# A change to a kernel

A Trainium2 kernel in Tile. Each change is traced through the code before it is run; then its result is given, and at the end why.

## The inputs

From the reference program:

~~~python
D_MODEL = 1024
BATCH = 1
SEQ = 512
DEPTH = 1
ATTN_GROUPS = ((128, 1), (512, 4), (2048, 16))
N_ATTN_GROUPS = len(ATTN_GROUPS)
HEADS_PER_GROUP = 6
ATTN_HEADS = N_ATTN_GROUPS * HEADS_PER_GROUP
HEAD_DIM = 64
ATTN_WIDTH = ATTN_HEADS * HEAD_DIM
ATTN_OUT_WIDTH = HEADS_PER_GROUP * HEAD_DIM
REL_BUCKETS = 32
REL_MAX_DISTANCE = 2048
POOL_WINDOWS = (2, 4, 8, 16)
POOL_WIDTH = D_MODEL
POOL_GROUP = POOL_WIDTH // len(POOL_WINDOWS)
SSD_INNER = D_MODEL
SSD_HEAD_DIM = 64
SSD_HEADS = SSD_INNER // SSD_HEAD_DIM
SSD_GROUPS = 2
SSD_STATE = 128
SSD_CONV = 4
SSD_CHUNK = 128
SSD_XBC = SSD_INNER + 2 * SSD_GROUPS * SSD_STATE
D_FF = 2816
FFN_CONV = 3
N_BRANCH = 3
NORM_EPS = 1e-6
IN_SPLIT_SIZES = (ATTN_WIDTH, ATTN_WIDTH, ATTN_WIDTH, POOL_WIDTH, SSD_INNER, SSD_XBC, SSD_HEADS, N_BRANCH * D_MODEL)
IN_WIDTH = sum(IN_SPLIT_SIZES)
kernel_name = "hybrid_gated_dilattn_pool_ssd_trunk"
~~~

The reference program's inputs, by name, type and shape:

~~~text
x: float32 [1, 512, 1024]
rel_bias: float32 [32, 18]
ln1_g: float32 [1, 1024]
w_in: float32 [1, 1024, 10128]
b_gate: float32 [1, 3072]
w_a: float32 [1, 384, 1024]
pool_w: float32 [1, 4, 256, 256]
pool_scale: float32 [1, 1024]
w_b: float32 [1, 1024, 1024]
ssd_conv_w: float32 [1, 4, 1536]
ssd_conv_b: float32 [1, 1536]
ssd_dt_bias: float32 [1, 16]
ssd_a_log: float32 [1, 16]
ssd_d: float32 [1, 16]
ssd_norm_w: float32 [1, 1024]
w_c: float32 [1, 1024, 1024]
w_o: float32 [1, 1024, 1024]
ln2_g: float32 [1, 1024]
ffn_w_up: float32 [1, 1024, 5632]
ffn_conv_w: float32 [1, 3, 5632]
ffn_conv_b: float32 [1, 5632]
ffn_w_down: float32 [1, 2816, 1024]
final_g: float32 [1024]
~~~

## The kernel

This version passes the check below. Parts that the changes do not touch are left out, as marked.

~~~python
import math
from contextlib import ExitStack
import numpy as np
import concourse.bass as bass
import concourse.tile as tile
from concourse import mybir
from concourse._compat import with_exitstack
F32 = mybir.dt.float32
F32R = mybir.dt.float32r
AF = mybir.ActivationFunctionType
OP = mybir.AluOpType
AX = mybir.AxisListType
P = 128
S = 512
D = 1024
KD = D // P
EPS = 1e-6
HEADS = 6
DH = 64
AW = 1152
GROUPS = ((128, 1), (512, 4), (2048, 16))
BUCKETS = 32
MAXDIST = 2048
NEG = -1e30
SH = 16
DFF = 2816
KF = DFF // P
C_Q, C_K, C_V = 0, AW, 2 * AW
C_POOL = 3 * AW
C_Z = C_POOL + D
C_XBC = C_Z + D
C_DT = C_XBC + 1536
C_GATE = C_DT + SH
R_OFF = (0, 384, 640)
R_LEN = (384, 256, 256)
R_ALL = 896
STEPS = (1, 1, 4)
def _bucket(dist):
    half = BUCKETS // 2
    if dist < half:
        return dist
    large = half + int(math.log(dist / half) / math.log(MAXDIST / half) * (BUCKETS - half))
    return min(large, BUCKETS - 1)
def _constants():
    eye = np.eye(P, dtype=np.float32)
    flip = np.ascontiguousarray(eye[::-1])
    tri = np.triu(np.ones((P, P), np.float32))
    hot = np.zeros((BUCKETS + 1, R_ALL), np.float32)
    for (window, dil), off, n, zero, step in zip(GROUPS, R_OFF, R_LEN, (255, 127, 127), STEPS):
        for j in range(n):
            rel = (zero - j) // step
            if (zero - j) % step == 0 and 0 <= rel <= window // dil:
                hot[_bucket(rel * dil), off + j] = 1.0
            else:
                hot[BUCKETS, off + j] = NEG
    ramp = np.ones((4, 16), np.float32)
    for g in range(4):
        w = 2 << g
        for t in range(w):
            ramp[g, t] = w / (t + 1.0)
    return {"c_eye": eye, "c_flip": flip, "c_tri": tri, "c_hot": hot, "c_ramp": ramp}
class Job:
    def __init__(self, parts, k, c, body):
        self.parts, self.k, self.c, self.body = parts, k, c, body
        self.raw = self.split = None
@with_exitstack
def trunk(ctx: ExitStack, tc, out, x, rel_bias, ln1_g, w_in, b_gate, w_a, pool_w, pool_scale, w_b,
          ssd_conv_w, ssd_conv_b, ssd_dt_bias, ssd_a_log, ssd_d, ssd_norm_w, w_c, w_o, ln2_g,
          ffn_w_up, ffn_conv_w, ffn_conv_b, ffn_w_down, final_g, c_eye, c_flip, c_tri, c_hot, c_ramp):
    nc = tc.nc
    act, dve, pool, pe, sp = nc.scalar, nc.vector, nc.gpsimd, nc.tensor, nc.sync
    x, w_in, w_a, w_b, w_c, w_o = x[0], w_in[0], w_a[0], w_b[0], w_c[0], w_o[0]
    w_up, w_down = ffn_w_up[0], ffn_w_down[0]
    out = out[0]
    cpool = ctx.enter_context(tc.tile_pool(name="const", bufs=1))
    rows = ctx.enter_context(tc.tile_pool(name="rows", bufs=1))
    wraw = ctx.enter_context(tc.tile_pool(name="wraw", bufs=2))
    wspl = ctx.enter_context(tc.tile_pool(name="wspl", bufs=2))
    upool = ctx.enter_context(tc.tile_pool(name="upool", bufs=1))
    big = ctx.enter_context(tc.tile_pool(name="big", bufs=NBIG))
    alp = ctx.enter_context(tc.tile_pool(name="alp", bufs=3))
    tiny = ctx.enter_context(tc.tile_pool(name="tiny", bufs=8))
    psum = ctx.enter_context(tc.tile_pool(name="psum", bufs=4, space=bass.MemoryType.PSUM))
    dram = ctx.enter_context(tc.tile_pool(name="dram", bufs=1, space=bass.MemoryType.DRAM))
    if ORDERED:
        ctx.enter_context(tc.manual_schedule(engines=ORDERED))
    def T(name, dt=F32, shape=(P, S)):
        return big.tile(list(shape), dt, name=name, tag="t")
    def A(name):
        return alp.tile([P, S], F32, name=name, tag="al")
    def MM(name):
        return psum.tile([P, S], F32, name=name, tag="mm")
    def SM(name):
        return psum.tile([P, S], F32, name=name, tag="sm")
    def small(name, shape, dt=F32):
        return tiny.tile(list(shape), dt, name=name, tag="tiny")
    eye = cpool.tile([P, P], F32, name="eye")
    tri = cpool.tile([P, P], F32, name="tri")
    ones = cpool.tile([P, P], F32, name="ones")
    waiting, running = [], []
    def step():
        for it in list(running):
            try:
                next(it)
            except StopIteration:
                running.remove(it)
        if waiting:
            it = waiting.pop(0)
            running.append(it)
            try:
                next(it)
            except StopIteration:
                running.remove(it)
    def finish():
        while waiting or running:
            step()
    def fetch(job):
        raw = job.raw = wraw.tile([P, job.k, job.c], F32, name="raw", tag="raw")
        at = 0
        for src in job.parts:
            n = src.shape[-1]
            sp.dma_start(raw[:, :, at:at + n], src)
            at += n
    def split(job, cuts=1):
        k, c = job.k, job.c
        h = wspl.tile([P, k, c], F32R, name="wh", tag="wh")
        l = wspl.tile([P, k, c], F32R, name="wl", tag="wl")
        w = c // cuts
        for i in range(cuts):
            o = slice(i * w, (i + 1) * w)
            act.copy(h[:, :, o], job.raw[:, :, o])
            dve.tensor_sub(l[:, :, o], job.raw[:, :, o], h[:, :, o].bitcast(F32))
        job.split = h, l
    def wsrc(w, k0, k1, c0, c1):
        return w[k0 * P:k1 * P, c0:c1].rearrange("(k p) c -> p k c", p=P)
    def mm3(ps, wh, wl, xh, xl, ks, first=True, last=True, flip=False):
        n, total = 0, 3 * len(ks)
        for a, b in ((wh, xh), (wh, xl), (wl, xh)):
            for k in ks:
                l, r = (b(k), a(k)) if flip else (a(k), b(k))
                pe.matmul(ps, l, r, start=first and n == 0, stop=last and n == total - 1)
                n += 1
    def chunk_a(ps, ws, j, xh, xl, ks, lo=0, hi=S, k0=0):
        wh, wl = ws
        mm3(ps[:, lo:hi], lambda k: wh[:, k0 + k, j * P:(j + 1) * P],
            lambda k: wl[:, k0 + k, j * P:(j + 1) * P],
            lambda k: xh(k)[:, lo:hi], lambda k: xl(k)[:, lo:hi], ks)
    def jobs_a(w, c0, count, xh, xl, nk, evac, width=256):
        per = width // P
        for i in range(0, count, per):
            def body(ws, i=i):
                for j in range(per):
                    ps = MM("pa")
                    chunk_a(ps, ws, j, xh, xl, range(nk))
                    evac(i + j, ps)
                    step()
            yield Job([wsrc(w, 0, nk, c0 + i * P, c0 + i * P + width)], nk, width, body)
    def jobs_b(parts_of, c, xh, xl, nk, evac, kstep=4, mk=None, blocks=range(4), tail=0):
        acc = {}
        starts = list(range(0, nk, kstep))
        held = []
        def use(k0, k1, ws, tb):
            wh, wl = ws
            mm3(acc[tb][:, :c], lambda k: wh[:, k - k0, :], lambda k: wl[:, k - k0, :],
                lambda k: xh(k, tb), lambda k: xl(k, tb), range(k0, k1),
                k0 == 0, k1 == nk, flip=True)
        for n, k0 in enumerate(starts):
            k1 = min(nk, k0 + kstep)
            def body(ws, n=n, k0=k0, k1=k1):
                if n == 0:
                    for tb in blocks:
                        acc[tb] = (mk or MM)("pb")
                late = n >= len(starts) - tail
                if late:
                    held.append((k0, k1, ws))
                if late and n < len(starts) - 1:
                    return
                for tb in blocks:
                    for a in (held if late else [(k0, k1, ws)]):
                        use(*a, tb)
                    if k1 == nk:
                        evac(tb, acc[tb])
                    step()
            yield Job(parts_of(k0, k1), k1 - k0, c, body)
    def rstd_of(ss, cols, n):
        sq, v, r, t, r2 = (small(nme, [P, cols]) for nme in ("sq", "v", "r", "rt", "r2"))
        dve.tensor_scalar(v, ss, 1.0 / n, EPS, OP.mult, OP.add)
        act.activation(sq, v, AF.Sqrt)
        dve.reciprocal(r, sq)
        if cols == 1:
            dve.scalar_tensor_tensor(t, r, v, r, OP.mult, OP.mult)
        else:
            dve.tensor_mul(t, r, r)
            dve.tensor_mul(t, t, v)
        dve.tensor_scalar(t, t, -0.5, 1.5, OP.mult, OP.add)
        dve.tensor_mul(r2, t, r)
        return r2
    def squares(eng, src, ss):
        junk = T("junk")
        if eng is act:
            act.activation(junk, src, AF.Square, accum_out=ss)
        else:
            dve.scalar_tensor_tensor(junk, src, 1.0, src, OP.mult, OP.mult, accum_out=ss)
    def grow(src):
        g = rows.tile([P, D], F32, name="grow", tag="grow")
        sp.dma_start(g, src.partition_broadcast(P))
        return g
    def norm_to_T(halves, g, uh, ul, tb):
        ss = small("ss", [P, 2])
        squares(act, halves[0], ss[:, 0:1])
        squares(dve, halves[1], ss[:, 1:2])
        xg = T("xg")
        pool.tensor_tensor(xg, halves[1], g[:, S:], OP.mult)
        s1 = small("s1", [P, 1])
        dve.tensor_tensor(s1, ss[:, 0:1], ss[:, 1:2], OP.add)
        r = rstd_of(s1, 1, D)
        us = [T("u0"), T("u1")]
        dve.scalar_tensor_tensor(us[0], halves[0], r, g[:, :S], OP.mult, OP.mult)
        act.mul(us[1], xg, r)
        yield
        for h in range(2):
            ps = SM("uT")
            for j in range(4):
                pe.transpose(ps[:, j * P:(j + 1) * P], us[h][:, j * P:(j + 1) * P], eye)
            pv = ps.rearrange("p (j t) -> p j t", j=4)
            hh = uh[:, 4 * h:4 * h + 4, tb * P:(tb + 1) * P]
            act.copy(hh, pv)
            dve.tensor_sub(ul[:, 4 * h:4 * h + 4, tb * P:(tb + 1) * P], pv, hh.bitcast(F32))
    uh = upool.tile([P, KD, S], F32R, name="uh", tag="uh")
    ul = upool.tile([P, KD, S], F32R, name="ul", tag="ul")
    def uhk(k):
        return uh[:, k, :]
    def ulk(k):
        return ul[:, k, :]
    def columns(specs, name):
        total = sum(n for _, n in specs)
        r = T(name + "r")
        c = cpool.tile([P, total], F32, name=name)
        at, offs = 0, []
        for src, n in specs:
            sp.dma_start(r[at:at + n, :P], src)
            offs.append(at)
            at += n
        def turn():
            ps = SM(name + "p")
            pe.transpose(ps[:, :total], r[:total, :P], eye[:total, :total])
            dve.tensor_copy(c, ps[:, :total])
        return c, offs, turn
    bias = []
    def bias_rows():
# ... lines 251 to 254 left out
        rd = dram.tile([HEADS, R_ALL], F32, name="rdram")
        dve.memset(relb[:, :18], 1.0)
        sp.dma_start(relb[:BUCKETS, :18], rel_bias)
        sp.dma_start(hot[0][:BUCKETS + 1, :S], c_hot[:, :S])
        sp.dma_start(hot[1][:BUCKETS + 1, :R_ALL - S], c_hot[:, S:])
        sp.dma_start(fl[:, :P], c_flip)
        yield
        def part(tiles, lo, n):
            i = lo // S
            return tiles[i][:, lo - i * S:lo - i * S + n]
        ps_r = [SM("psr0"), SM("psr1")]
        for g, (off, n) in enumerate(zip(R_OFF, R_LEN)):
            lo = off
            while lo < off + n:
                m = min(off + n, (lo // S + 1) * S) - lo
                pe.matmul(part(ps_r, lo, m)[:HEADS], relb[:BUCKETS + 1, 6 * g:6 * g + 6],
                          part(hot, lo, m)[:BUCKETS + 1], start=True, stop=True)
                lo += m
        for i in range(2):
            m = (S, R_ALL - S)[i]
            dve.tensor_copy(rv[i][:HEADS, :m], ps_r[i][:HEADS, :m])
            sp.dma_start(rd[:, i * S:i * S + m], rv[i][:HEADS, :m])
        for i in range(6):
            b = T(f"b{i}")
            spans = ((0, 256, 0),) if i < 3 else ((1, P, 0), (2, P, 256))
            for g, width, at in spans:
                src = bass.AP(tensor=rd.tensor, offset=rd.offset + R_OFF[g] + 2 * (i % 3) * R_ALL,
                              ap=[[1, P], [R_ALL, 2], [1, width]])
# ... lines 283 to 291 left out
    def bias_of(g, h):
        if g == 0:
            return bias[h // 2][:, (h % 2) * 256:(h % 2) * 256 + 256]
        o = 256 * (g - 1) + (h % 2) * P
        return bias[3 + h // 2][:, o:o + P]
    def perm(ap, g):
        return ap if g == 0 else ap.rearrange("p (j r) -> p r j", r=4)
    def grouped(ap, g):
        return ap if g == 0 else ap.rearrange("p (r j) -> p r j", r=4)
    def vstat(u, k, g, b):
        return u[:, k, b * P:(b + 1) * P] if g == 0 else u[:, k, b:S:4]
    dtr = cpool.tile([P, 4, SH], F32, name="dtr")
    V, QK, OT, NM, LS = {}, {}, {}, {}, {}
    def v_jobs(g):
        extra = SH if g == 0 else 0
        def parts(k0, k1):
            c = C_V + 384 * g
            r = [wsrc(w_in, k0, k1, c, c + 384)]
            if extra:
                r.append(wsrc(w_in, k0, k1, C_DT, C_DT + SH))
            return r
        def evac(tb, ps):
            t = T(f"v{g}")
            (act.copy if tb % 2 else dve.tensor_copy)(t[:, :384], ps[:, :384])
            if extra:
                dve.tensor_copy(dtr[:, tb, :], ps[:, 384:400])
            V[g, tb] = t
        return jobs_b(parts, 384 + extra, lambda k, tb: vstat(uh, k, g, tb),
                      lambda k, tb: vstat(ul, k, g, tb), KD, evac)
    def qk_jobs(g):
        for i in range(3):
            def body(ws, i=i):
                for j, which in enumerate("qk"):
                    ps = MM("pqk")
                    chunk_a(ps, ws, j, uhk, ulk, range(KD))
                    t = T(f"{which}{g}")
                    if which == "q":
                        act.mul(grouped(t, g), perm(ps, g), 0.125)
                    else:
                        dve.tensor_copy(grouped(t, g), perm(ps, g))
                    QK[which, g, i] = t
                    step()
            cq, ck = C_Q + 384 * g + i * P, C_K + 384 * g + i * P
            yield Job([wsrc(w_in, 0, KD, cq, cq + P), wsrc(w_in, 0, KD, ck, ck + P)], KD, 256, body)
    def attend(g):
        nm = cpool.tile([P, 4, HEADS], F32, name=f"nm{g}")
        ls = cpool.tile([P, 4, HEADS], F32, name=f"ls{g}")
        if g == 0:
            banks = [[(1, 0, 2), (2, 1, 2)], [(3, 2, 2), (0, 0, 1)]]
        else:
            banks = [[(n, n, 1) for n in range(4)]]
        outs = {}
        def item(h, nb, bank):
            c, pb = h // 2, DH * (h % 2)
            q, k = QK["q", g, c], QK["k", g, c]
            b = bias_of(g, h)
            ps = SM("ps")
            off, spans = 0, []
            for n, kb, w in bank:
                pe.matmul(ps[:, off:off + w * P], q[pb:pb + DH, n * P:(n + 1) * P],
                          k[pb:pb + DH, kb * P:(kb + w) * P], start=True, stop=True)
                spans.append((n, kb, w, off))
                off += w * P
            total = off
            sb, pr = T("sb"), T("pr")
            if g == 0 and total == 384:
                dve.tensor_tensor(sb[:, :256], ps[:, :256], b, OP.add)
                dve.tensor_tensor(sb[:, 256:384], ps[:, 256:384], b[:, P:], OP.add)
                for n, kb, w, off in spans:
                    dve.tensor_reduce(nm[:, n, h:h + 1], sb[:, off:off + w * P],
                                      AX.X, OP.max, negate=True)
            else:
                n = len(bank)
                dve.tensor_tensor(sb.rearrange("p (n c) -> p n c", n=n),
                                  ps.rearrange("p (n c) -> p n c", n=n),
                                  b.unsqueeze(1).to_broadcast([P, n, S // n]), OP.add)
                n0 = bank[0][0]
                dve.tensor_reduce(nm[:, n0:n0 + n, h], sb.rearrange("p (n c) -> p n c", n=n),
                                  AX.X, OP.max, negate=True)
            for n, kb, w, off in spans:
                act.activation(pr[:, off:off + w * P], sb[:, off:off + w * P], AF.Exp,
                               bias=nm[:, n, h:h + 1], accum_out=ls[:, n, h:h + 1])
            yield
            yield
            pt = SM("pt")
            for o in range(0, total, P):
                pe.transpose(pt[:, o:o + P], pr[:, o:o + P], eye)
            prt = T("prt")
            (act.copy if h % 2 else dve.tensor_copy)(prt[:, :total], pt[:, :total])
            yield
            if c not in outs:
                outs[c] = SM("po")
            po = outs[c]
            for n, kb, w, off in spans:
                for i in range(w):
                    pe.matmul(po[pb:pb + DH, n * P:(n + 1) * P],
                              V[g, kb + i][:, h * DH:(h + 1) * DH],
                              prt[:, off + i * P:off + (i + 1) * P], start=i == 0, stop=i == w - 1)
            if h % 2 and nb == len(banks) - 1:
                o = T(f"o{g}")
                (act.copy if c % 2 else dve.tensor_copy)(perm(o, g), grouped(po, g))
                OT[g, c] = o
        def stats():
            for src, store, nme in ((nm, NM, "nmT"), (ls, LS, "lsT")):
                ps = SM("pst")
                for n in range(4):
                    pe.transpose(ps[:HEADS, n * P:(n + 1) * P], src[:, n, :], eye)
                t = T(nme)
                dve.tensor_copy(perm(t[:HEADS], g), grouped(ps[:HEADS], g))
                store[g] = t
            return
            yield
        for h in range(HEADS):
            for nb, bank in enumerate(banks):
                waiting.append(item(h, nb, bank))
        waiting.append(stats())
    AO = []
    def combine():
# ... lines 410 to 426 left out
        wd = dram.tile([3, HEADS, S], F32, name="wd")
# ... lines 428 to 446 left out
    def split_o(c):
        ah, al = T("ah", F32R), T("al", F32R)
        act.copy(ah, OT[0, c])
        dve.tensor_sub(al, OT[0, c], ah.bitcast(F32))
        AO.append((ah, al))
    ramp = cpool.tile([P, 4, 16], F32, name="ramp")
    DP, YB = {}, {}
    def pool_evac(m, ps):
        g = m // 2
        w = 2 << g
        u = T("pu")
        act.copy(u, ps)
        cur, sh = u, 1
        while sh < w:
            nxt = T("psw")
            pool.tensor_tensor(nxt[:, sh:], cur[:, sh:], cur[:, :S - sh], OP.add)
            pool.tensor_copy(nxt[:, :sh], cur[:, :sh])
            cur, sh = nxt, sh * 2
        pool.tensor_tensor(cur[:, :w], cur[:, :w], ramp[:, g, :w], OP.mult)
        def later():
            yield
            d = T("pd")
            dve.scalar_tensor_tensor(d, cur, 1.0 / w, u, OP.mult, OP.subtract)
            dh, dl = T("pdh", F32R), T("pdl", F32R)
            act.copy(dh, d)
            dve.tensor_sub(dl, d, dh.bitcast(F32))
            DP[m] = (dh, dl)
        running.append(later())
    def pool_out_job():
        def body(ws):
            for m in range(8):
                g, j = m // 2, m % 2
                ps = MM("ppw")
                chunk_a(ps, ws, j, lambda k: DP[2 * g + k][0], lambda k: DP[2 * g + k][1], range(2),
                        k0=2 * g)
                yh, yl = T("ybh", F32R), T("ybl", F32R)
                sc = col[:, o_ps + m:o_ps + m + 1]
                act.mul(yh, ps, sc)
                dve.scalar_tensor_tensor(yl, ps, sc, yh.bitcast(F32), OP.mult, OP.subtract)
                YB[m] = (yh, yl)
                if m % 4 == 3:
                    step()
        yield Job([pool_w[0].rearrange("g (k p) d -> p (g k) d", p=P)], 8, 256, body)
    XS, YT, Y = {}, {}, {}
    def xbc_evac(m, ps):
        t = T("xcv")
        act.activation(t, ps, AF.Identity, bias=col[:, o_cb + m:o_cb + m + 1],
                       scale=col[:, o_cw + 36 + m:o_cw + 36 + m + 1])
        for k in range(3):
            sh = 3 - k
            dve.scalar_tensor_tensor(t[:, sh:], ps[:, :S - sh],
                                     col[:, o_cw + 12 * k + m:o_cw + 12 * k + m + 1],
                                     t[:, sh:], OP.mult, OP.add)
        XS[m] = t
    n16 = 4 * SH
    cst = {}
    def ssd_prep():
        f = lambda nme: cst.setdefault(nme, cpool.tile([P, n16], F32, name=nme))
        b16 = cst["b16"] = cpool.tile([P, 3, SH], F32, name="b16")
        for i, src in enumerate((ssd_dt_bias, ssd_a_log, ssd_d)):
            sp.dma_start(b16[:, i, :], src[0].partition_broadcast(P))
        yield
        v4 = lambda t: t.rearrange("p (a b) -> p a b", a=4)
        bc = lambda i: b16[:, i, :].unsqueeze(1).to_broadcast([P, 4, SH])
        xx, t, u, s, zz, dtv, a = (f(nme) for nme in ("dtx", "dtt", "dtu", "dts", "dtz", "dtv", "dta"))
        dve.tensor_tensor(v4(xx), dtr, bc(0), OP.add)
        dve.scalar_tensor_tensor(t, xx, -1.0, xx, OP.mult, OP.max)
        act.activation(t, t, AF.Exp, scale=-1.0)
        act.activation(b16[:, 1, :], b16[:, 1, :], AF.Exp)
        yield
        dve.tensor_scalar(u, t, 2.0, None, OP.add)
        dve.reciprocal(u, u)
        dve.tensor_mul(s, t, u)
        dve.tensor_mul(zz, s, s)
        dve.tensor_scalar(u, zz, 2.0 / 17, 2.0 / 15, OP.mult, OP.add)
        for d in (13, 11, 9, 7, 5, 3, 1):
            dve.tensor_mul(u, u, zz)
            dve.tensor_scalar(u, u, 2.0 / d, None, OP.add)
        dve.tensor_mul(u, u, s)
        dve.scalar_tensor_tensor(dtv, xx, 0.0, u, OP.max, OP.add)
        dve.scalar_tensor_tensor(v4(a), v4(dtv), -1.0, bc(1), OP.mult, OP.mult)
        yield
        ps = SM("pcs")
        pe.matmul(ps[:, :n16], tri, a, start=True, stop=True)
        pe.matmul(ps[:, n16:2 * n16], ones, a, start=True, stop=True)
        acs, tot, dec, ea = (f(nme) for nme in ("acs", "tot", "dec", "ea"))
        dve.tensor_copy(acs, ps[:, :n16])
        dve.tensor_copy(tot, ps[:, n16:2 * n16])
        dve.tensor_tensor(dec, tot, acs, OP.subtract)
        act.activation(dec, dec, AF.Exp)
        act.activation(tot, tot, AF.Exp)
        act.activation(ea, acs, AF.Exp)
        yield
        pt = SM("pact")
        for c in range(4):
            pe.transpose(pt[:SH, c * P:(c + 1) * P], acs[:, c * SH:(c + 1) * SH], eye)
        at = T("acst")
        dve.tensor_copy(at[:SH], pt[:SH])
        ad = cst["ad"] = dram.tile([SH, S], F32, name="ad")
        sp.dma_start(ad, at[:SH])
    def hb(t, c, h0, n=8):
        return t[:, c * SH + h0:c * SH + h0 + n].unsqueeze(2).to_broadcast([P, n, DH])
    def h3(t):
        return t.rearrange("p (h d) -> p h d", h=8)
    btok, prev = {}, {}
    def btok_item(gi):
        ps = SM("pbt")
        for c in range(4):
            pe.transpose(ps[:, c * P:(c + 1) * P], XS[8 + gi][:, c * P:(c + 1) * P], eye)
        t = btok[gi] = T("btok")
        act.copy(t, ps)
        return
        yield
    def ssd_item(c, gi):
# ... lines 561 to 568 left out
        ps = SM("pxs")
        for j in range(4):
            pe.transpose(ps[:, j * P:(j + 1) * P], XS[4 * gi + j][:, cs], eye)
        xc, y = T("xc"), T("y")
        dve.tensor_tensor(h3(xc), h3(ps), hb(dtv, c, 8 * gi), OP.mult)
        dve.tensor_tensor(h3(y), h3(ps), b16[:, 2, 8 * gi:8 * gi + 8].unsqueeze(2)
                          .to_broadcast([P, 8, DH]), OP.mult)
        Y[c, gi] = y
        pcb = SM("pcb")
        pe.matmul(pcb[:, :P], XS[8 + gi][:, cs], XS[10 + gi][:, cs], start=True, stop=True)
        cbt = T("cbt", F32, (P, P))
        dve.tensor_tensor(cbt, pcb[:, :P], tri, OP.mult)
        if c < 3:
            xd = T("xd")
            pool.tensor_tensor(h3(xd), h3(xc), hb(dec, c, 8 * gi), OP.mult)
        yield
        for q in range(2):
            a3 = als[q].rearrange("p (h l) -> p h l", h=4)
            for j in range(4):
                i = c * SH + 8 * gi + 4 * q + j
                dve.tensor_scalar(a3[:, j, :], a3[:, j, :], acs[:, i:i + 1], 0.0, OP.subtract, OP.min)
            act.activation(als[q], als[q], AF.Exp)
            eng = pool if q else dve
            eng.tensor_tensor(a3, a3, cbt.unsqueeze(1).to_broadcast([P, 4, P]), OP.mult)
        if c and c < 3:
            nw = T("st")
            pool.tensor_tensor(h3(nw), h3(prev[gi]), hb(tot, c, 8 * gi), OP.mult)
        yield
        yield
        py = SM("py")
        for q in range(2):
            for j in range(4):
                o = (4 * q + j) * DH
                pe.matmul(py[:, o:o + DH], als[q][:, j * P:(j + 1) * P], xc[:, o:o + DH],
                          start=True, stop=True)
        if c:
            po = SM("pyo")
            pe.matmul(po, XS[10 + gi][:, cs], prev[gi], start=True, stop=True)
            t = T("yo")
            dve.tensor_tensor(h3(t), h3(po), hb(ea, c, 8 * gi), OP.mult)
        dve.tensor_tensor(y, y, py, OP.add)
        if c:
            pool.tensor_tensor(y, y, t, OP.add)
# ... lines 612 to 620 left out
    def ssd_start():
        for m in range(12):
            act.activation(XS[m], XS[m], AF.Silu)
        for gi in range(2):
            waiting.append(btok_item(gi))
        for c in range(4):
            for gi in range(2):
                waiting.append(ssd_item(c, gi))
                waiting.append(iter(()))
    ssg = cpool.tile([P, 8], F32, name="ssg")
    def z_jobs(gi):
        def evac(tb, ps):
            t = T("zs")
            act.activation(t, ps, AF.Silu)
            y = Y[tb, gi]
            dve.tensor_tensor(y, y, t, OP.mult)
            squares(act, y, ssg[:, 4 * gi + tb:4 * gi + tb + 1])
        return jobs_b(lambda k0, k1: [wsrc(w_in, k0, k1, C_Z + S * gi, C_Z + S * gi + S)], S,
                      lambda k, tb: uh[:, k, tb * P:(tb + 1) * P],
                      lambda k, tb: ul[:, k, tb * P:(tb + 1) * P], KD, evac)
# ... lines 641 to 643 left out
        for tb in range(4):
# ... lines 645 to 658 left out
    MG, MH, SG = {}, {}, {}
    def gate_jobs(b, lo=0, hi=8):
        def evac(m, ps):
            s = SG[b, lo + m] = T("sg")
            o = o_bg + 8 * b + lo + m
            act.activation(s, ps, AF.Sigmoid, bias=col[:, o:o + 1])
        return jobs_a(w_in, C_GATE + b * D + lo * P, hi - lo, uhk, ulk, KD, evac)
    def branch_jobs(b, w, parts, nk, last=False):
        def evac(m, ps):
            s = SG[b, m]
            dve.tensor_tensor(s, s, ps, OP.mult)
            if m not in MG:
                MG[m] = s
                return
            (dve if last else pool).tensor_tensor(MG[m], MG[m], s, OP.add)
            if last:
                h, l = T("mgh", F32R), T("mgl", F32R)
                act.copy(h, MG[m])
                dve.tensor_sub(l, MG[m], h.bitcast(F32))
                MH[m] = (h, l)
        return jobs_a(w, 0, 8, lambda k: parts[k][0], lambda k: parts[k][1], nk, evac,
                      width=256 if nk > 4 else 512)
    X1 = {}
    nxt = {}
    def load_x1():
        nxt["g2"] = grow(ln2_g[0])
        for tb in range(4):
            for h in range(2):
                t = X1[tb, h] = T("x1")
                sp.dma_start(t, x[tb * P:(tb + 1) * P, h * S:(h + 1) * S])
    def wo_jobs(pair, h):
        def evac(tb, ps):
            t = X1[tb, h]
            dve.tensor_tensor(t, t, ps, OP.add)
            if h:
                if "uh" not in nxt:
                    nxt["uh"] = upool.tile([P, KD, S], F32R, name="uh2", tag="uh")
                    nxt["ul"] = upool.tile([P, KD, S], F32R, name="ul2", tag="ul")
                running.append(norm_to_T([X1[tb, 0], X1[tb, 1]], nxt["g2"], nxt["uh"], nxt["ul"], tb))
        return jobs_b(lambda k0, k1: [wsrc(w_o, k0, k1, h * S, h * S + S)], S,
                      lambda k, tb: MH[k][0][:, tb * P:(tb + 1) * P],
                      lambda k, tb: MH[k][1][:, tb * P:(tb + 1) * P], KD, evac,
                      blocks=(2 * pair, 2 * pair + 1))
    ACTS = {}
    ff = {}
    def ff_cols():
        ff["c0"], (ff["w0"],), t0 = columns([
            (ffn_conv_w[0].rearrange("k (c p) -> (k c) p", p=P)[0:128], 128)], "fcol0")
        ff["c1"], (ff["w1"], ff["b"]), t1 = columns([
            (ffn_conv_w[0].rearrange("k (c p) -> (k c) p", p=P)[128:132], 4),
            (ffn_conv_b[0].rearrange("(c p) -> c p", p=P), 44)], "fcol1")
        def turn():
            yield
            yield
            t0()
            t1()
        running.append(turn())
    def fw(k, m):
        i = 44 * k + m
        return ff["c0"][:, i:i + 1] if i < 128 else ff["c1"][:, i - 128:i - 127]
    HC = {}
    def up_evac(m, ps):
        t = HC[m] = T("hc")
        act.activation(t, ps, AF.Identity, bias=ff["c1"][:, ff["b"] + m:ff["b"] + m + 1], scale=fw(2, m))
        for k in range(2):
            sh = 2 - k
            dve.scalar_tensor_tensor(t[:, sh:], ps[:, :S - sh], fw(k, m), t[:, sh:], OP.mult, OP.add)
        if m < KF:
            act.activation(t, t, AF.Silu)
            return
        a = HC[m - KF]
        pool.tensor_tensor(a, a, t, OP.mult)
        def later():
            yield
            h, l = T("fh", F32R), T("fl", F32R)
            act.copy(h, a)
            dve.tensor_sub(l, a, h.bitcast(F32))
            ACTS[m - KF] = (h, l)
        running.append(later())
    def up_jobs():
        held = []
        for p in range(KF // 2):
            for half in range(2):
                def body(ws, p=p, half=half):
                    uh2, ul2 = nxt["uh"], nxt["ul"]
                    xh, xl = (lambda k: uh2[:, k, :]), (lambda k: ul2[:, k, :])
                    if p == 0:
                        for j in range(2):
                            ps = MM("pu")
                            chunk_a(ps, ws, j, xh, xl, range(KD), 0, 256)
                            held.append((ws, j, ps, KF * half + j))
                            step()
                        if half == 0:
                            return
                        for ws_, j, ps, m in held:
                            chunk_a(ps, ws_, j, xh, xl, range(KD), 256, S)
                            up_evac(m, ps)
                            step()
                        return
                    for j in range(2):
                        ps = MM("pu")
                        chunk_a(ps, ws, j, xh, xl, range(KD))
                        up_evac(KF * half + 2 * p + j, ps)
                        step()
                c = half * DFF + p * 256
                yield Job([wsrc(w_up, 0, KD, c, c + 256)], KD, 256, body)
    fin = {}
    def down_jobs(h):
        def evac(tb, ps):
            gf = fin["g"]
            t = X1[tb, h]
            dve.tensor_tensor(t, t, ps, OP.add)
            if h == 0:
                ss = fin[tb] = cpool.tile([P, 2], F32, name=f"fss{tb}")
                squares(act, t, ss[:, 0:1])
                pool.tensor_tensor(t, t, gf[:, :S], OP.mult)
                return
            ss = fin[tb]
            squares(act, t, ss[:, 1:2])
            s1 = small("s1", [P, 1])
            dve.tensor_tensor(s1, ss[:, 0:1], ss[:, 1:2], OP.add)
            r = rstd_of(s1, 1, D)
            dve.scalar_tensor_tensor(t, t, r, gf[:, S:], OP.mult, OP.mult)
            act.mul(X1[tb, 0], X1[tb, 0], r)
            for i in (1, 0):
                sp.dma_start(out[tb * P:(tb + 1) * P, i * S:(i + 1) * S], X1[tb, i])
        return jobs_b(lambda k0, k1: [wsrc(w_down, k0, k1, h * S, h * S + S)], S,
                      lambda k, tb: ACTS[k][0][:, tb * P:(tb + 1) * P],
                      lambda k, tb: ACTS[k][1][:, tb * P:(tb + 1) * P], KF, evac,
                      mk=(MM, SM)[h], tail=2 if h else 0)
    class Call:
        def __init__(self, fn):
            self.fn = fn
    def program():
        yield from jobs_a(w_in, C_POOL, 8, uhk, ulk, KD, pool_evac)
        yield Call(lambda: waiting.append(bias_rows()))
        yield from gate_jobs(1)
        yield from pool_out_job()
        yield from branch_jobs(1, w_b, YB, 8)
        for g in range(3):
            yield from v_jobs(g)
            yield from qk_jobs(g)
            yield Call(lambda g=g: attend(g))
            if g == 0:
                yield Call(lambda: waiting.insert(0, ssd_prep()))
        yield Call(lambda: waiting.append(combine()))
        yield from jobs_a(w_in, C_XBC, 12, uhk, ulk, KD, xbc_evac)
        yield Call(ssd_start)
        yield from gate_jobs(0)
        yield from branch_jobs(0, w_a, AO, 3)
        yield Call(lambda: cst.setdefault("norm_w", grow(ssd_norm_w[0])))
        yield from gate_jobs(2, 0, 4)
        yield from z_jobs(0)
        yield from z_jobs(1)
        yield Call(lambda: waiting.extend([y_norm(0), y_norm(1)]))
        yield from gate_jobs(2, 4, 8)
        yield Call(finish)
        yield from branch_jobs(2, w_c, YT, 8, last=True)
        yield Call(load_x1)
        for pair in range(2):
            for h in range(2):
                yield from wo_jobs(pair, h)
            if pair == 0:
                yield Call(ff_cols)
        yield from up_jobs()
        yield Call(lambda: fin.setdefault("g", grow(final_g)))
        yield Call(finish)
        yield from down_jobs(0)
        yield from down_jobs(1)
    jobs = list(program())
    weights = [j for j in jobs if isinstance(j, Job)]
    xin, warm = {}, small("warm", [P, 1])
    dve.memset(warm, 1.0)
    act.activation(warm, warm, AF.Sqrt)
    for tb in range(4):
        for h in range(2):
            t = xin[tb, h] = T("xin")
            sp.dma_start(t, x[tb * P:(tb + 1) * P, h * S:(h + 1) * S])
        if tb == 0:
            g1 = grow(ln1_g[0])
            sp.dma_start(eye, c_eye)
        if tb in (1, 3):
            fetch(weights[tb // 2])
    sp.dma_start(tri, c_tri)
    sp.dma_start(ramp, c_ramp.partition_broadcast(P))
    col, (o_cw, o_cb, o_bg, o_ps), turn = columns([
        (ssd_conv_w[0].rearrange("k (c p) -> (k c) p", p=P), 48),
        (ssd_conv_b[0].rearrange("(c p) -> c p", p=P), 12),
        (b_gate[0].rearrange("(c p) -> c p", p=P), 24),
        (pool_scale[0].rearrange("(c p) -> c p", p=P), 8)], "col")
    dve.memset(ones, 1.0)
    blocks = [norm_to_T([xin[tb, 0], xin[tb, 1]], g1, uh, ul, tb) for tb in range(4)]
    def go(tb):
        next(blocks[tb], None)
    first = []
    def begin(n, lo, hi):
        for j in range(2):
            if lo == 0:
                first.append(MM("pa"))
            chunk_a(first[2 * n + j], weights[n].split, j, uhk, ulk, range(KD), lo, hi)
            if hi == S:
                pool_evac(2 * n + j, first[2 * n + j])
                step()
    go(0), go(0), go(1)
    split(weights[0], 2)
    go(1)
    go(2)
    begin(0, 0, 256)
    go(2), go(3)
    split(weights[1])
    go(3)
    begin(1, 0, 256)
    turn()
    fetch(weights[2])
    fetch(weights[3])
    begin(0, 256, S)
    split(weights[2])
    begin(1, 256, S)
    n = 0
    for job in jobs:
        if not isinstance(job, Job):
            job.fn()
            continue
        if n >= 2:
            if n + 1 < len(weights) and weights[n + 1].split is None:
                split(weights[n + 1])
            if n + 2 < len(weights) and weights[n + 2].raw is None:
                fetch(weights[n + 2])
            if n + 3 < len(weights) and weights[n + 3].raw is None:
                fetch(weights[n + 3])
            job.body(job.split)
        n += 1
    finish()
from concourse.engine_type import EngineType
ORDERED = {EngineType.PE, EngineType.Activation, EngineType.DVE, EngineType.Pool}
NBIG = 55
_INS = ['x', 'rel_bias', 'ln1_g', 'w_in', 'b_gate', 'w_a', 'pool_w', 'pool_scale', 'w_b',
        'ssd_conv_w', 'ssd_conv_b', 'ssd_dt_bias', 'ssd_a_log', 'ssd_d', 'ssd_norm_w', 'w_c',
        'w_o', 'ln2_g', 'ffn_w_up', 'ffn_conv_w', 'ffn_conv_b', 'ffn_w_down', 'final_g']
def kernel(**inputs):
    import concourse.bacc as _bacc
    from concourse.bass_utils import run_bass_kernel_spmd as _run
    nc = _bacc.Bacc("TRN2", target_bir_lowering=False, num_devices=1, dynamic_dma_scratch_size=1024)
    arrays, args = {}, {}
    def put(name, a):
        a = np.ascontiguousarray(a)
        arrays[f"in_{name}_dram"] = a
        args[name] = nc.dram_tensor(f"in_{name}_dram", a.shape, mybir.dt.from_np(a.dtype),
                                    kind="ExternalInput").ap()
# ... lines 908 to 911 left out
    o = nc.dram_tensor("out_0_dram", (1, S, D), F32, kind="ExternalOutput").ap()
# ... lines 913 to 917 left out
~~~

## The check

Each version is built for the chip and then run in the instruction-level simulator with its race detector on. The run must end, and the outputs must be finite and agree with the reference within bounds. A version can fail by a data race, a semaphore race, a deadlock, NaN or inf, wrong values, a read of memory that it has not written, or a refusal by the build. The simulator fills memory that was never written with NaN and refuses most reads of bytes that still belong to an earlier tile. Tile gives a tile its slot at its first write; tiles of one tag take their slots in the order in which the code first writes them, while other ready work may be reordered; a deadlock over slots is found when the kernel is built. The race detector takes semaphore waits and drains, with what follows from them, as order. Queue order serves between TensorE's matmuls and transposes, except in the row-tile case below; on another engine it does not order a compute instruction's write after an earlier compute instruction's read, whatever the distance. It also counts as data races, when nothing orders them, two engines on one PSUM bank and 32-partition quadrant, reads included; two matmuls from different row tiles of one tiling mode into one bank and quadrant; and two Pool instructions in which different Q7 cores both read or both write the same 16 partitions, the cores being counted from each operand's start partition. A wait on an engine's compute instruction covers its earlier compute instructions. Most reads of SBUF or PSUM bytes last written under another tensor's name are refused, padding included.

## Change 1, to the kernel above

~~~diff
--- before.py
+++ after.py
@@ -114,13 +114,14 @@
     def finish():
         while waiting or running:
             step()
-    def fetch(job):
+    def fetch(job, cuts=1):
         raw = job.raw = wraw.tile([P, job.k, job.c], F32, name="raw", tag="raw")
         at = 0
         for src in job.parts:
-            n = src.shape[-1]
-            sp.dma_start(raw[:, :, at:at + n], src)
-            at += n
+            n = src.shape[-1] // cuts
+            for i in range(cuts):
+                sp.dma_start(raw[:, :, at:at + n], src[:, :, i * n:(i + 1) * n])
+                at += n
     def split(job, cuts=1):
         k, c = job.k, job.c
         h = wspl.tile([P, k, c], F32R, name="wh", tag="wh")
@@ -180,7 +181,8 @@
                         use(*a, tb)
                     if k1 == nk:
                         evac(tb, acc[tb])
-                    step()
+                    if tb % 2:
+                        step()
             yield Job(parts_of(k0, k1), k1 - k0, c, body)
     def rstd_of(ss, cols, n):
         sq, v, r, t, r2 = (small(nme, [P, cols]) for nme in ("sq", "v", "r", "rt", "r2"))
@@ -205,19 +207,18 @@
         g = rows.tile([P, D], F32, name="grow", tag="grow")
         sp.dma_start(g, src.partition_broadcast(P))
         return g
-    def norm_to_T(halves, g, uh, ul, tb):
-        ss = small("ss", [P, 2])
+    def norm_squares(halves, g):
+        ss, xg = small("ss", [P, 2]), T("xg")
         squares(act, halves[0], ss[:, 0:1])
         squares(dve, halves[1], ss[:, 1:2])
-        xg = T("xg")
         pool.tensor_tensor(xg, halves[1], g[:, S:], OP.mult)
-        s1 = small("s1", [P, 1])
-        dve.tensor_tensor(s1, ss[:, 0:1], ss[:, 1:2], OP.add)
-        r = rstd_of(s1, 1, D)
+        return ss, xg
+    def norm_apply(halves, g, xg, r):
         us = [T("u0"), T("u1")]
         dve.scalar_tensor_tensor(us[0], halves[0], r, g[:, :S], OP.mult, OP.mult)
         act.mul(us[1], xg, r)
-        yield
+        return us
+    def norm_turn(us, uh, ul, tb):
         for h in range(2):
             ps = SM("uT")
             for j in range(4):
@@ -226,6 +227,13 @@
             hh = uh[:, 4 * h:4 * h + 4, tb * P:(tb + 1) * P]
             act.copy(hh, pv)
             dve.tensor_sub(ul[:, 4 * h:4 * h + 4, tb * P:(tb + 1) * P], pv, hh.bitcast(F32))
+    def norm_item(halves, g, uh, ul, tb):
+        ss, xg = norm_squares(halves, g)
+        s1 = small("s1", [P, 1])
+        dve.tensor_tensor(s1, ss[:, 0:1], ss[:, 1:2], OP.add)
+        us = norm_apply(halves, g, xg, rstd_of(s1, 1, D))
+        yield
+        norm_turn(us, uh, ul, tb)
     uh = upool.tile([P, KD, S], F32R, name="uh", tag="uh")
     ul = upool.tile([P, KD, S], F32R, name="ul", tag="ul")
     def uhk(k):
@@ -258,6 +266,7 @@
         sp.dma_start(hot[0][:BUCKETS + 1, :S], c_hot[:, :S])
         sp.dma_start(hot[1][:BUCKETS + 1, :R_ALL - S], c_hot[:, S:])
         sp.dma_start(fl[:, :P], c_flip)
+        yield
         yield
         def part(tiles, lo, n):
             i = lo // S
@@ -526,6 +535,7 @@
         dve.scalar_tensor_tensor(dtv, xx, 0.0, u, OP.max, OP.add)
         dve.scalar_tensor_tensor(v4(a), v4(dtv), -1.0, bc(1), OP.mult, OP.mult)
         yield
+        yield
         ps = SM("pcs")
         pe.matmul(ps[:, :n16], tri, a, start=True, stop=True)
         pe.matmul(ps[:, n16:2 * n16], ones, a, start=True, stop=True)
@@ -588,8 +598,7 @@
                 i = c * SH + 8 * gi + 4 * q + j
                 dve.tensor_scalar(a3[:, j, :], a3[:, j, :], acs[:, i:i + 1], 0.0, OP.subtract, OP.min)
             act.activation(als[q], als[q], AF.Exp)
-            eng = pool if q else dve
-            eng.tensor_tensor(a3, a3, cbt.unsqueeze(1).to_broadcast([P, 4, P]), OP.mult)
+            dve.tensor_tensor(a3, a3, cbt.unsqueeze(1).to_broadcast([P, 4, P]), OP.mult)
         if c and c < 3:
             nw = T("st")
             pool.tensor_tensor(h3(nw), h3(prev[gi]), hb(tot, c, 8 * gi), OP.mult)
@@ -680,6 +689,7 @@
                       width=256 if nk > 4 else 512)
     X1 = {}
     nxt = {}
+    late = []
     def load_x1():
         nxt["g2"] = grow(ln2_g[0])
         for tb in range(4):
@@ -694,7 +704,9 @@
                 if "uh" not in nxt:
                     nxt["uh"] = upool.tile([P, KD, S], F32R, name="uh2", tag="uh")
                     nxt["ul"] = upool.tile([P, KD, S], F32R, name="ul2", tag="ul")
-                running.append(norm_to_T([X1[tb, 0], X1[tb, 1]], nxt["g2"], nxt["uh"], nxt["ul"], tb))
+                it = norm_item([X1[tb, 0], X1[tb, 1]], nxt["g2"], nxt["uh"], nxt["ul"], tb)
+                next(it)
+                (late if pair else running).append(it)
         return jobs_b(lambda k0, k1: [wsrc(w_o, k0, k1, h * S, h * S + S)], S,
                       lambda k, tb: MH[k][0][:, tb * P:(tb + 1) * P],
                       lambda k, tb: MH[k][1][:, tb * P:(tb + 1) * P], KD, evac,
@@ -747,7 +759,8 @@
                             ps = MM("pu")
                             chunk_a(ps, ws, j, xh, xl, range(KD), 0, 256)
                             held.append((ws, j, ps, KF * half + j))
-                            step()
+                            if len(held) in (2, 3):
+                                next(late.pop(0), None)
                         if half == 0:
                             return
                         for ws_, j, ps, m in held:
@@ -828,46 +841,59 @@
     jobs = list(program())
     weights = [j for j in jobs if isinstance(j, Job)]
     xin, warm = {}, small("warm", [P, 1])
+    dve.memset(ones, 1.0)
     dve.memset(warm, 1.0)
     act.activation(warm, warm, AF.Sqrt)
-    for tb in range(4):
+    wm = SM("wm")
+    for i in range(WARM):
+        pe.matmul(wm[:, :P], ones, ones, start=True, stop=True)
+    def load_x(tb):
         for h in range(2):
             t = xin[tb, h] = T("xin")
             sp.dma_start(t, x[tb * P:(tb + 1) * P, h * S:(h + 1) * S])
-        if tb == 0:
-            g1 = grow(ln1_g[0])
-            sp.dma_start(eye, c_eye)
-        if tb in (1, 3):
-            fetch(weights[tb // 2])
-    sp.dma_start(tri, c_tri)
+    load_x(0)
+    load_x(1)
+    g1 = grow(ln1_g[0])
+    sp.dma_start(eye, c_eye)
+    fetch(weights[0], 2)
+    fetch(weights[1])
+    load_x(2)
+    load_x(3)
     sp.dma_start(ramp, c_ramp.partition_broadcast(P))
     col, (o_cw, o_cb, o_bg, o_ps), turn = columns([
         (ssd_conv_w[0].rearrange("k (c p) -> (k c) p", p=P), 48),
         (ssd_conv_b[0].rearrange("(c p) -> c p", p=P), 12),
         (b_gate[0].rearrange("(c p) -> c p", p=P), 24),
         (pool_scale[0].rearrange("(c p) -> c p", p=P), 8)], "col")
-    dve.memset(ones, 1.0)
-    blocks = [norm_to_T([xin[tb, 0], xin[tb, 1]], g1, uh, ul, tb) for tb in range(4)]
-    def go(tb):
-        next(blocks[tb], None)
-    first = []
+    sp.dma_start(tri, c_tri)
+    def norm_pair(tb):
+        pairs = [[xin[t, 0], xin[t, 1]] for t in (tb, tb + 1)]
+        sq = [norm_squares(p, g1) for p in pairs]
+        s2 = small("s2", [P, 2])
+        for i in range(2):
+            dve.tensor_tensor(s2[:, i:i + 1], sq[i][0][:, 0:1], sq[i][0][:, 1:2], OP.add)
+        r = rstd_of(s2, 2, D)
+        us = [norm_apply(pairs[i], g1, sq[i][1], r[:, i:i + 1]) for i in range(2)]
+        return lambda: [norm_turn(us[i], uh, ul, tb + i) for i in range(2)]
+    first = [MM("pa") for _ in range(4)]
     def begin(n, lo, hi):
-        for j in range(2):
-            if lo == 0:
-                first.append(MM("pa"))
-            chunk_a(first[2 * n + j], weights[n].split, j, uhk, ulk, range(KD), lo, hi)
-            if hi == S:
+        wh, wl = weights[n].split
+        for a, b, i in ((wh, uh, 0), (wh, ul, 1), (wl, uh, 2)):
+            for j in range(2):
+                for k in range(KD):
+                    pe.matmul(first[2 * n + j][:, lo:hi], a[:, k, j * P:(j + 1) * P], b[:, k, lo:hi],
+                              start=i + k == 0, stop=i == 2 and k == KD - 1)
+        if hi == S:
+            for j in range(2):
                 pool_evac(2 * n + j, first[2 * n + j])
                 step()
-    go(0), go(0), go(1)
+    norm_pair(0)()
     split(weights[0], 2)
-    go(1)
-    go(2)
     begin(0, 0, 256)
-    go(2), go(3)
-    split(weights[1])
-    go(3)
+    split(weights[1], 2)
+    go = norm_pair(2)
     begin(1, 0, 256)
+    go()
     turn()
     fetch(weights[2])
     fetch(weights[3])
@@ -892,6 +918,7 @@
 from concourse.engine_type import EngineType
 ORDERED = {EngineType.PE, EngineType.Activation, EngineType.DVE, EngineType.Pool}
 NBIG = 55
+WARM = 24
 _INS = ['x', 'rel_bias', 'ln1_g', 'w_in', 'b_gate', 'w_a', 'pool_w', 'pool_scale', 'w_b',
         'ssd_conv_w', 'ssd_conv_b', 'ssd_dt_bias', 'ssd_a_log', 'ssd_d', 'ssd_norm_w', 'w_c',
         'w_o', 'ln2_g', 'ffn_w_up', 'ffn_conv_w', 'ffn_conv_b', 'ffn_w_down', 'final_g']
~~~

### Trace

1. The diff, in order.
 - `fetch` gains `cuts`: column-sliced DMAs into tag "raw".
 - `jobs_b` steps only after odd `tb`.
 - `norm_to_T` becomes `norm_squares`, `norm_apply`, `norm_turn` and `norm_item`, touching "tiny", "t", "sm", `uh` and `ul`.
 - `bias_rows` and `ssd_prep` gain a yield each.
 - The SSD mask multiply is all on DVE.
 - A list `late` is added; `wo_jobs` runs the first part of each norm at once and parks pair 1's items in `late`.
 - `up_jobs` at p == 0 replaces `step()` by `next(late.pop(0), None)` when `len(held)` is 2 or 3.
 - The prologue gets 24 warm-up matmuls into an "sm" tile, a new load order, `norm_pair` and a new `begin`.

2. `fetch(weights[0], 2)`: the part is 256 wide, so n = 128 and the slices are 0:128 and 128:256. The source slices match. With cuts=1 the old addresses return. Whole tile written.

3. Warm-up: `dve.memset(ones, 1.0)` precedes the matmuls that read `ones`. `wm` takes one of four "sm" banks and its last accessor is the 24th matmul, so the bank returns. Same-engine writes to it have TensorE queue order.

4. `norm_pair`: does "tiny" (8 slots) run out? First writes are ss, ss, s2, v, sq, r, rt, r2: eight names, and warm was last used earlier. The ss tiles end at s2, so fewer than eight are live at once. Both columns of `s2` are written before `rstd_of(s2, 2, D)`, which takes the `tensor_mul` path. `r[:, i:i+1]` is a [P, 1] scalar, legal for both engines.

5. `begin`: four "mm" tiles, four banks. For n = 0, `start=i + k == 0` is true once per j and half; stop falls at i = 2, k = 7. The second half's start clears the bits of the whole bank, but the Trainium skill's PSUM page says data stay, and the first half's group has already ended. The two open groups (j = 0, 1) sit in different banks. `begin(·, 0, 256)` reads blocks 0 and 1, turned by `norm_pair(0)()`; `go()` turns 2 and 3 before `begin(0, 256, S)`.

6. Fewer steps in `jobs_b`: is some item late? `attend(0)` leaves 14 waiting; `v_jobs(1)` and `qk_jobs(1)` give 4 + 6 = 10 steps, leaving 4. `attend(1)` makes 11, ten more steps leave 1. `attend(2)` and `combine` make 9, and the 12 xbc steps drain them. `ssd_start` queues 18; gates and branch 0 give 16 steps and `gate_jobs(2, 0, 4)` gives 4. The last `ssd_item` is popped at 17 and reaches its `py` part at 20, before any z evac. The hidden tails of `combine` and `ssd_item` are not judged.

7. `ff_cols`' turn needs three steps; pair 1 of wo gives 2 jobs x 2 halves x 1 = 4. `ff["c1"]` is ready before `up_evac`. The SSD multiply on DVE reads `cbt` and `als[q]`, both written before it, and Tile adds the wait from the ACT Exp. The added yields only delay `bias_rows` and `ssd_prep` by one step each, long before their readers.

8. `late`: pair 0 items sit in `running`, and the step after tb = 1 turns blocks 0 and 1 into `uh2`. Pair 1 puts tb 2 and tb 3 in `late`. In `up_jobs`, the p = 0, half = 0 body ends its j = 0 with held 1 and its j = 1 with held 2, so tb 2 is turned. The half = 1 body has held 3 after j = 0, so tb 3 is turned there, then held 4. Two pops, two items: no empty list. Data are written before the reads of 256:512 in code order. So values are fine if the engines can keep that order.

9. Can they? The weight splits share the ACT and DVE streams, so the main loop matters. Let H be the index of the half = 0 job. For job H: `split(weights[n + 1])` writes the split of H+1, then body H runs. For job H+1: `split(weights[n + 1])` writes the split of H+2 first, then body H+1. Tags "wh" and "wl" have bufs=2. Slots at that point:
 - H holds one, because `held` keeps its `ws`, and its last readers are `chunk_a(ps, ws_, j, xh, xl, range(KD), 256, S)` inside body H+1.
 - H+1 holds the other.
 - H+2 therefore needs H's slot.

10. The ACT order around it, fixed because `ORDERED` contains Activation: first `act.copy(h[:, :, o], job.raw[:, :, o])` for H+2, then, inside body H+1, `norm_turn` of tb 3 with `act.copy(hh, pv)` into `uh2[:, :, 384:512]`.
 - The H+2 copy waits for release of H's `wh`.
 - That release waits for the PE matmuls of H on columns 256:512.
 - Those matmuls read `uh2` columns 384:512, written by the tb 3 `act.copy(hh, pv)`.
 - That copy stands behind the H+2 copy on ACT.
 The chain closes on itself. DVE has the same loop through "wl" and the `ul` write.

11. Did the old code have this loop? There, `step()` after tb 3's wo evac ran its first part and tb 2's turn; the first `step()` of body H turned tb 3. Both turns preceded the split of H+2, so PE could finish H's second half while ACT waited. The move of tb 3's turn from body H to body H+1 carries it across the split. Could another slot free up? H+1's split is also read later in body H+1, so no.

12. Weighing: the prologue, step counts and late pops close. The cycle of steps 9 and 10 needs no timing luck; it holds on every schedule that respects the manual order, and the build's slot allocation should meet it before any simulation. The forecast is a deadlock over the two "wh" slots at the first up-projection pair.

Verdict before the run: it deadlocks (chance of passing: 4 in 100).

### Result

The version deadlocked.

~~~text
DeadlockException: Deadlock detected!
Tile wh_5543 (needed by I-5545, InstTensorCopy from kernel.py::132) is waiting for a slot of tag 'wh' (without tag= or offset=, a tile's tag is its name) of pool 'wspl' (bufs=2); all of that tag's slots are held by wh_5393, wh_5473.
Tile raw_5547 (needed by I-5548, InstDMACopy from kernel.py::123) is waiting for a slot of tag 'raw' (without tag= or offset=, a tile's tag is its name) of pool 'wraw' (bufs=2); all of that tag's slots are held by raw_5397, raw_5477.
If the tiles on a line above must be live at the same time, raise bufs= for their tag or give some of them another tag.
  line 940, in kernel: with tile.TileContext(nc) as tc:
~~~

## Trying a fix

Steps 9 and 10 found it: `wh_5543` is the H+2 split, and `wh_5393` and `wh_5473` are those of H and H+1. `raw_5547` waits behind that split's reads of `raw_5397`. Block 3 must be turned inside body H, where `len(held)` is 1 and 2.

~~~diff
--- before.py
+++ after.py
@@ -760,5 +760,5 @@
                             chunk_a(ps, ws, j, xh, xl, range(KD), 0, 256)
                             held.append((ws, j, ps, KF * half + j))
-                            if len(held) in (2, 3):
+                            if len(held) in (1, 2):
                                 next(late.pop(0), None)
                         if half == 0:
~~~

Both turns now precede the H+2 split on ACT and DVE, so the matmuls of H on columns 256:512 can finish and release its weight slots. The two pops still match the two items, and the first chunks read only columns 0:256. The patch adds no tile. What remains is a fault that the deadlock hid, chiefly in the left-out tails of `ssd_item` and `combine` under the changed step counts; that weighs modestly. Chance of passing: 88 in 100.

The patched version passed the check.

The run confirms that with both pops in body H the build and the check complete; the patched version was not run on a chip. The patch cures the fault and keeps `late`, but each of the two turns now comes one chunk earlier than in change 1. "Block 3 must be turned inside body H" is too strong: a turn just before the H+2 split, or that split moved behind H's second-half chunks and block 3's turn, would also break the cycle.

## Why change 1 failed

Tag `wh` of `wspl` has two slots, and `ORDERED` fixes the order on PE, Activation, DVE and Pool. A copy that waits for a slot must therefore not stand ahead of work on its own engine that the slot's last readers need. Before the change, the first `step()` of body H turned block 3, ahead of the H+2 split.

On a chip. The build stops while the instructions are being ordered, so no program exists and nothing reaches a chip.

The trace in hindsight. The forecast was right. Steps 9 and 10 decided it and hold, and step 11 explained correctly why the earlier order was safe.

Recounted and agreeing: 14 items after `attend(0)` and `ssd_prep`, 4 + 6 steps per group, 18 queued by `ssd_start`, four steps in wo pair 1, two pops from `late`.

The runs settle the `wh` cycle. The matching loop through `wl` in step 10 is not named by the message, though the code supports it; the same one-line patch opens both. Step 6 left the tails of `combine` and `ssd_item` unjudged because they are left out; the patched version passed with the change's step counts, so they hid no fault that the check finds.

To carry over. When work that produces a matmul operand is moved later under a fixed engine order, check whether it falls behind an instruction on its own engine, here a weight split, whose first write waits for a slot held by the matmuls needing that operand. List the holders of the tag at that first write, including tiles kept alive by a list such as `held`.
